# A change to a kernel

A Trainium2 kernel in Tile. Each change is traced through the code before it is run; then its result is given, and at the end why.

## The inputs

From the reference program:

~~~python
D_MODEL = 1024
BATCH = 1
SEQ = 256
DEPTH = 2
HEAD_DIM = 64
GRID_W = 64
Q_BLOCK = 128
EPS = 1e-6
NEG_BIG = -1e30
F_MIN = 1e-6
A_HEADS = 6
A_KV_HEADS = 2
ROPE_THETA = 10000.0
B_HEADS = 4
B_KEY_DIM = 64
B_CHUNK = 64
C_HEADS = 6
C_KV_HEADS = 2
C_BRANCHES = ((128, 1), (512, 4), (2048, 16))
D_FF = 2816
CONV_W = 3
A_W = A_HEADS * HEAD_DIM
B_W = B_HEADS * HEAD_DIM
B_K = B_HEADS * B_KEY_DIM
C_W = C_HEADS * HEAD_DIM
MIX_W = A_W + B_W + C_W
SPLITS = (A_W, A_KV_HEADS * HEAD_DIM, A_KV_HEADS * HEAD_DIM,
          B_K, B_K, B_K, B_W, B_W,
          C_W, C_KV_HEADS * HEAD_DIM, C_KV_HEADS * HEAD_DIM)
IN_W = sum(SPLITS)
CONV_CH = 512
CONV_K = 3
FOX_HEADS = 8
FOX_WIDTH = FOX_HEADS * HEAD_DIM
EVEN_IN = 3 * CONV_CH + 3 * FOX_WIDTH + FOX_HEADS
NSA_GROUPS = 4
NSA_HPG = 4
NSA_HEADS = NSA_GROUPS * NSA_HPG
NSA_WIDTH = NSA_HEADS * HEAD_DIM
NSA_KV = NSA_GROUPS * HEAD_DIM
CMP_LEN = 32
CMP_STRIDE = 16
SLC_LEN = 64
SLC_TOPN = 16
WINDOW = 512
SLC_QCHUNK = 16
def setup_inputs(seed=0):
    out = dict(first_inputs(seed))
    for name, value in second_inputs(seed + 1).items():
        if name != "x":
            out[name + "_2"] = value
    return out
def setup_inputs(seed=0):
    import zlib
    import numpy as np
    out = dict(_drawn_inputs(seed))
    spreads = {}
    factors = {'norm_g': 4.089,
     'a_q_norm': 8.0,
     'a_k_norm': 8.0,
     'b_out_norm': 8.0,
     'c_q_norm': 8.0,
     'c_k_norm': 8.0,
     'conv_b': 5.767,
     'ada_b_2': 5.015,
     'norm_g_2': 2.739,
     'even_q_g_2': 56.248,
     'even_k_g_2': 56.525,
     'odd_b_gate_2': 64.0,
     'odd_q_g_2': 47.817,
     'odd_k_g_2': 43.206,
     'odd_cmp_pos_2': 50.295,
     'rel_table_2': 26.28,
     'even_b_f_2': 30.912,
     'odd_cmp_w1_2': 3.312,
     'odd_cmp_w2_2': 2.738,
     'peer_w_q_2': 3.102,
     'peer_keys_2': 3.149,
     'peer_u_2': 3.807,
     'peer_v_2': 3.122}
    for name, (base, spread) in spreads.items():
        noise = np.random.default_rng([zlib.crc32(name.encode()), seed]).standard_normal(out[name].shape)
        drawn = base * np.exp(spread * noise) if base else spread * noise
        out[name] = jnp.asarray(drawn.astype(out[name].dtype))
    for name, factor in factors.items():
        out[name] = (out[name] * factor).astype(out[name].dtype)
    return out
~~~

## The kernel

This version passes the check below. Parts that the changes do not touch are left out, as marked.

~~~python
from contextlib import ExitStack
from itertools import chain
import math
import numpy as np
import concourse.bass as bass
import concourse.tile as tile
from concourse import mybir
from concourse.masks import make_identity
F32 = mybir.dt.float32
F32R = mybir.dt.float32r
BF16 = mybir.dt.bfloat16
I32 = mybir.dt.int32
# ... lines 13 to 15 left out
OP = mybir.AluOpType
AX = mybir.AxisListType
PSUM = bass.MemoryType.PSUM
S = 256
# ... lines 20 to 22 left out
NEG = -1e30
# ... lines 24 to 33 left out
SPINS = [0.8, 0.8, 0.7, 1.0]
# ... lines 35 to 104 left out
def _vectors(i):
    cols = []
    at = [0]
# ... lines 108 to 145 left out
def _constants():
# ... lines 147 to 190 left out
    oh = np.zeros((33, 384), np.float32)
# ... lines 192 to 198 left out
    nn = np.arange(15)[None, :]
# ... lines 200 to 237 left out
class Prog:
    def __init__(self, tc, A, out, first=0, last=8):
        self.tc, self.nc, self.A, self.out = tc, tc.nc, A, out
        self.first, self.last = first, last
# ... lines 242 to 247 left out
    def pool(self, name, bufs, space=None, side=None):
        kw = {}
        if space is not None:
            kw["space"] = space
        if side is not None:
            kw["side"] = side
        return self.tc.tile_pool(name=name, bufs=bufs, reuse_waits="tile", **kw)
    def vec(self, name, k=None):
        o, n = VEC[name]
        o -= self.vec0
        return self.vecs[:, o : o + n] if k is None else self.vecs[:, o + k : o + k + 1]
# ... lines 259 to 269 left out
    def beside(self, gens, spin):
        self.side += gens
        self.turn, self.spin = 0.0, spin
    def step(self):
# ... lines 274 to 278 left out
    def drain(self, pace=0.0):
        while self.side:
            n = len(self.side)
            self.step()
            self.background(pace)
            if len(self.side) == n:
                self.side.append(self.side.pop(0))
# ... lines 286 to 317 left out
    def psum(self, es, mm, mi, att):
        self.pn = getattr(self, "pn", 0) + 1
        if mm:
            self.mm = es.enter_context(self.pool(name=f"mm{self.pn}", bufs=mm, space=PSUM))
        if mi:
            self.mi = es.enter_context(self.pool(name=f"mi{self.pn}", bufs=mi, space=PSUM))
        if att:
            self.at = es.enter_context(self.pool(name=f"at{self.pn}", bufs=att, space=PSUM))
    def bank(self):
        return self.mm.tile([128, 512], F32, name="mm", tag="mm")
    def bank2(self):
        return self.bank().rearrange("p (a b)->p a b", a=2)
# ... lines 330 to 334 left out
    def mm3(self, ps, w, x, start, stop):
        nc = self.nc
        (wh, wl), (xh, xl) = w, x
        a = nc.tensor.matmul(ps, wh, xh, start=start, stop=False)
        nc.tensor.matmul(ps, wh, xl, start=False, stop=False)
        return a, nc.tensor.matmul(ps, wl, xh, start=False, stop=stop)
    def gemm(self, w, blocks, x, consume, kc=8, early=False):
        blocks = list(blocks)
        if early and self.pre is not None:
            n = min(EARLY, len(blocks))
            self.gemm_early(w, blocks[:n], consume)
            blocks = blocks[n:]
        for b in blocks:
            p = self.bank()[:, 0:S]
            self.gemm_block(p, w, b, x, kc)
            consume(b, p)
    def gemm_block(self, p, w, b, x, kc, first=True, last=True):
# ... lines 352 to 372 left out
    def gemm_v(self, w, hi, lo, V):
        nc = self.nc
        ps = [self.bank() for _ in range(2)]
        for i in range(4):
            raw = self.load(w[i].rearrange("p (k n)->p k n", n=512), [128, 2, 512])
            wh, wl = self.split(raw, [128, 2, 512])
            for q in range(2):
                k = 2 * i + q
                for tb in range(2):
                    t = slice(tb * 128, tb * 128 + 128)
                    self.mm3r(ps[tb], (hi[:, k, t], lo[:, k, t]), (wh[:, q, :], wl[:, q, :]), k == 0, k == 7)
            self.between()
        for tb in range(2):
            nc.scalar.copy(V[:, tb, :], ps[tb])
# ... lines 387 to 392 left out
        nc.scalar.activation(y, src, AF.Abs_reciprocal_sqrt, bias=self.eps[:P, 0:1], scale=inv_n)
# ... lines 394 to 400 left out
        self.nn = getattr(self, "nn", 0) + 1
# ... lines 402 to 430 left out
        ps = self.ssp.tile([128, 512], F32, name="ss", tag="ss")
# ... lines 432 to 437 left out
    def norm(self, l, which):
        nc = self.nc
        first = self.ahead is None
# ... lines 441 to 459 left out
    def residual(self, gate, nxt=None):
# ... lines 461 to 463 left out
        def consume(b, p):
# ... lines 465 to 479 left out
        ps = self.ssp.tile([128, 512], F32, name="ss", tag="ss")
        return ps[:nh, 0:S]
    def head_bc(self, rstd, nh, c):
        ps = self.mi.tile([128, 512], F32, name="mi", tag="mi")
        self.nc.tensor.matmul(ps[:, 0:S], self.selT[:nh, c, :], rstd, start=True, stop=True)
        return ps[:, 0:S]
    def probs_T(self, pool, P0, P1, causal):
        nc = self.nc
        pt = self.mi.tile([128, 2, S], F32, name="mi", tag="mi")
        T = pool.tile([128, 2, S], F32, name="PT", tag="PT", bufs=2)
# ... lines 490 to 500 left out
    def split_o(self, p, hi, lo, c):
        nc = self.nc
        nc.scalar.copy(hi[:, c, :], p)
        nc.vector.tensor_sub(lo[:, c, :], p, hi[:, c, :])
    def mixers(self, l):
        tc, nc, A = self.tc, self.nc, self.A
        self.norm(l, 0)
        with ExitStack() as es:
# ... lines 509 to 522 left out
            qg = big.tile([128, 8, S], F32, name="qg")
            V = big.tile([128, 2, 512], F32, name="V")
# ... lines 525 to 527 left out
            def consume(b, p):
                if b < 4:
                    nc.scalar.activation(f[:, b, :], p, AF.Sigmoid)
                elif b < 6:
                    for e in range(2):
                        h = 2 * (b - 4) + e
                        src = p[64 * e : 64 * e + 64, :]
# ... lines 535 to 548 left out
            oh, ol = self.pair(0)
            def attend(mixer):
                q0 = 4 * mixer
                vo = 384 * mixer
# ... lines 553 to 566 left out
                for c in range(3):
                    o = self.at.tile([128, S], F32, name="o", tag="o")
                    for hf in range(2):
                        yield
                        off = 64 * hf
                        h = 3 * hf + c
                        qT = qg[off : off + 64, q0 + c, :]
                        kT = qg[off : off + 64, q0 + 3, :]
                        sp = self.at.tile([128, 2, S], F32, name="s", tag="s", bufs=2)
                        Pm = wk.tile([128, 2, S], F32, name="P", tag="P")
                        st = wk.tile([128, 8], F32, name="st", tag="st")
                        for qb in range(2):
                            nc.tensor.matmul(sp[:, qb, :], qT[:, qb * 128 : qb * 128 + 128], kT, start=True, stop=True)
                        if mixer == 0:
                            nc.vector.tensor_reduce(out=st[:, 0:2], in_=sp, op=OP.max, axis=AX.X)
                            nc.vector.tensor_scalar(out=st[:, 2:4], in0=st[:, 0:2], scalar1=-0.125, scalar2=None, op0=OP.mult)
                            for qb in range(2):
                                nc.scalar.activation(Pm[:, qb, :], sp[:, qb, :], AF.Exp, bias=st[:, 2 + qb : 3 + qb],
                                                     scale=0.125, accum_out=st[:, 4 + qb : 5 + qb])
                        else:
                            for qb in range(2):
                                nc.vector.tensor_tensor_reduce(
                                    out=Pm[:, qb, :], in0=sp[:, qb, :], in1=dil[:, h, 128 - 128 * qb : 384 - 128 * qb],
                                    scale=1.0, scalar=NEG, op0=OP.add, op1=OP.max, accum_out=st[:, qb : qb + 1])
                            nc.vector.tensor_scalar(out=st[:, 2:4], in0=st[:, 0:2], scalar1=-1.0, scalar2=None, op0=OP.mult)
                            for qb in range(2):
                                nc.scalar.activation(Pm[:, qb, :], Pm[:, qb, :], AF.Exp, bias=st[:, 2 + qb : 3 + qb],
                                                     accum_out=st[:, 4 + qb : 5 + qb])
# ... lines 595 to 598 left out
                        T = self.probs_T(wk, Pm[:, 0, :], Pm[:, 1, :], False)
# ... lines 600 to 610 left out
            self.drain(DRAIN[l])
            gate = self.mod_part(l, 2)
            self.gemm(A[f"wout{l}"], range(8), (oh, ol), self.residual(gate, (l, 1) if self.last > 2 * l + 1 else None))
    def hgrn(self, l, big, wk, f, q, g, V, lev, oh, ol, after):
# ... lines 615 to 634 left out
        at = big.tile([128, 2, 4, S], F32, name="attn")
# ... lines 636 to 642 left out
                ps = self.mi.tile([128, 4, 128], F32, name="mi", tag="mi")
# ... lines 644 to 673 left out
                    ps = self.mi.tile([128, 4, 128], F32, name="mi", tag="mi")
# ... lines 675 to 680 left out
        for c in range(2):
            o = self.mi.tile([128, 512], F32, name="mi", tag="mi")[:, 0:S]
            for e in range(2):
                h = 2 * c + e
                for sb in range(2):
                    nc.tensor.matmul(o[64 * e : 64 * e + 64, :], V[:, sb, 128 + 64 * h : 192 + 64 * h], at[:, sb, h, :],
# ... lines 687 to 690 left out
            nc.vector.scalar_tensor_tensor(out=oc[:, c, :], in0=o, scalar=self.vec(f"bog{l}"), in1=g[:, c, :],
                                           op0=OP.mult, op1=OP.mult)
        rstd = self.rsqrt(wk, ss, 8, S, 1.0 / 64, "Kt")
        for c in range(2):
            bc = self.head_bc(rstd, 8, c)
            nc.vector.tensor_mul(oc[:, c, :], oc[:, c, :], bc)
            nc.scalar.copy(oh[:, 6 + c, :], oc[:, c, :])
            nc.vector.tensor_sub(ol[:, 6 + c, :], oc[:, c, :], oh[:, 6 + c, :])
    def ffn(self, l):
        tc, nc, A = self.tc, self.nc, self.A
        self.norm(l, 1)
        with ExitStack() as es:
            big = es.enter_context(self.pool(name=f"ffn{l}", bufs=1))
            wk = es.enter_context(self.pool(name=f"fwk{l}", bufs=2))
            acp = es.enter_context(self.pool(name=f"acc{l}", bufs=1, space=PSUM))
            ah = big.tile([128, NFF - NROW, S], F32R, name="ah")
            al = big.tile([128, NFF - NROW, S], F32R, name="al")
            cw = [self.vec(f"cw{l}{k}") for k in range(3)]
            cb = self.vec(f"cb{l}")
# ... lines 710 to 713 left out
            def consume(b, p):
# ... lines 715 to 717 left out
                nc.scalar.activation(y, p, AF.Identity, scale=cw[1][:, k : k + 1], bias=cb[:, k : k + 1])
                nc.vector.scalar_tensor_tensor(out=y[:, 1:S], in0=p[:, 0 : S - 1], scalar=cw[0][:, k : k + 1],
                                               in1=y[:, 1:S], op0=OP.mult, op1=OP.add)
                nc.vector.scalar_tensor_tensor(out=y[:, 0 : S - 1], in0=p[:, 1:S], scalar=cw[2][:, k : k + 1],
                                               in1=y[:, 0 : S - 1], op0=OP.mult, op1=OP.add)
                ys[e] = y
                if e == 1:
# ... lines 725 to 733 left out
                    nc.scalar.copy(h, y)
# ... lines 735 to 737 left out
            def down(j):
# ... lines 739 to 741 left out
                for k in range(8):
                    a, _ = self.mm3(accs[k], (w[0][:, k, :], w[1][:, k, :]), rows[j], j == 0 and k % 2 == 0, False)
# ... lines 744 to 747 left out
            self.gemm(A[f"wup{l}"], range(2 * NFF), self.h, consume, early=True)
            gate = self.mod_part(l, 5)
            add = self.residual(gate, (l + 1, 0) if l + 1 < self.last / 2 else None)
            for b in range(8):
                self.gemm_block(accs[b], A[f"wdn{l}"], b, (ah, al), NFF - NROW, first=False, last=b % 2 == 1)
                if b % 2 == 1:
                    add(b - 1, accs[b - 1])
                    add(b, accs[b])
    def even(self):
        tc, nc, A = self.tc, self.nc, self.A
        l = 2
        self.norm(l, 0)
        with ExitStack() as es:
            big = es.enter_context(self.pool(name="ev", bufs=1))
            wk = es.enter_context(self.pool(name="evw", bufs=2))
# ... lines 763 to 767 left out
            qg = big.tile([128, 8, S], F32, name="qg")
            V = big.tile([128, 2, 512], F32, name="V")
            oh, ol = self.pair(0)
            qs = big.tile([128, 1], F32, name="qs")
            nc.vector.tensor_scalar(out=qs, in0=self.vec("eqg"), scalar1=0.125, scalar2=None, op0=OP.mult)
            ss = self.head_ss(16)
            cu = {}
            def consume(b, p):
                if b < 8:
                    sq = wk.tile([128, S], F32, name="hsq", tag="hsq")
                    nc.scalar.activation(sq, p, AF.Square)
                    nc.scalar.activation(qg[:, b, :], p, AF.Copy, scale=(qs if b < 4 else self.vec("ekg")))
                    nc.tensor.matmul(ss, self.sel[:, b, 0:16], sq, start=(b == 0), stop=(b == 7))
                    return
                j, k = divmod(b - 8, 3)
                if k == 0:
                    u = wk.tile([128, S + 2], F32, name="cu", tag="cu")
                    nc.vector.memset(u[:, 0:2], 0.0)
                    nc.scalar.copy(u[:, 2:], p)
                    cu[0] = u
                elif k == 1:
# ... lines 789 to 791 left out
                    w = [self.vec(f"ecw{i}")[:, j : j + 1] for i in range(3)]
                    nc.scalar.activation(y, u[:, 2 : S + 2], AF.Copy, scale=w[2])
                    nc.vector.scalar_tensor_tensor(out=y, in0=u[:, 1 : S + 1], scalar=w[1], in1=y, op0=OP.mult, op1=OP.add)
                    nc.vector.scalar_tensor_tensor(out=y, in0=u[:, 0:S], scalar=w[0], in1=y, op0=OP.mult, op1=OP.add)
                    cu[1] = y
                else:
                    y = cu[1]
                    nc.vector.tensor_mul(y, y, p)
                    nc.scalar.copy(oh[:, j, :], y)
                    nc.vector.tensor_sub(ol[:, j, :], y, oh[:, j, :])
            def attend():
                rstd = self.rsqrt(big, ss, 16, S, 1.0 / 64, "rsh")
                for c in (4, 0, 5, 1, 6, 2, 7, 3):
                    bc = self.head_bc(rstd, 16, c)
                    nc.vector.tensor_mul(qg[:, c, :], qg[:, c, :], bc)
                for c in range(4):
                    o = self.at.tile([128, S], F32, name="o", tag="o")
                    for hf in range(2):
                        yield
                        off = 64 * hf
                        h = 2 * c + hf
                        qT = qg[off : off + 64, c, :]
                        kT = qg[off : off + 64, 4 + c, :]
                        sp = self.at.tile([128, 2, S], F32, name="s", tag="s", bufs=2)
                        Pm = wk.tile([128, 2, S], F32, name="P", tag="P")
                        st = wk.tile([128, 8], F32, name="st", tag="st")
                        for qb in range(2):
                            n = 128 + 128 * qb
                            t = slice(qb * 128, qb * 128 + 128)
                            a = nc.tensor.matmul(sp[:, qb, 0:n], qT[:, t], kT[:, 0:n], start=True, stop=False)
                            z = nc.tensor.matmul(sp[:, qb, 0:n], L2[:, h, t], R2[:, h, 0:n], start=False, stop=True)
# ... lines 823 to 825 left out
                            nc.vector.tensor_tensor_reduce(
                                out=Pm[:, qb, 0:n], in0=sp[:, qb, 0:n], in1=causal[:, S - n :], scale=1.0, scalar=NEG,
                                op0=OP.add, op1=OP.max, accum_out=st[:, qb : qb + 1])
                        nc.vector.tensor_scalar(out=st[:, 2:4], in0=st[:, 0:2], scalar1=-1.0, scalar2=None, op0=OP.mult)
                        for qb in range(2):
                            n = 128 + 128 * qb
                            nc.scalar.activation(Pm[:, qb, 0:n], Pm[:, qb, 0:n], AF.Exp, bias=st[:, 2 + qb : 3 + qb],
                                                 accum_out=st[:, 4 + qb : 5 + qb])
                        nc.vector.reciprocal(st[:, 6:8], st[:, 4:6])
                        for qb in range(2):
                            n = 128 + 128 * qb
                            nc.vector.tensor_scalar(out=Pm[:, qb, 0:n], in0=Pm[:, qb, 0:n], scalar1=st[:, 6 + qb : 7 + qb],
                                                    scalar2=None, op0=OP.mult)
                        T = self.probs_T(wk, Pm[:, 0, :], Pm[:, 1, :], True)
                        nc.tensor.matmul(o[off : off + 64, :], V[:, 0, 64 * h : 64 * h + 64], T[:, 0, :], start=True, stop=False)
                        nc.tensor.matmul(o[off : off + 64, 128:256], V[:, 1, 64 * h : 64 * h + 64], T[:, 1, 128:256],
                                         start=False, stop=True)
                    self.split_o(o, oh, ol, 4 + c)
            self.gemm(A["ewin"], range(8), self.h, consume, early=True)
            self.forget_gates(big, L2, R2)
            self.gemm_v(A["ewv"], *self.h, V)
            self.beside([attend()], SPINS[2])
            self.gemm(A["ewin"], range(8, 20), self.h, consume)
            self.drain(DRAIN[2])
            gate = self.mod_part(l, 2)
            self.gemm(A["ewout"], range(8), (oh, ol), self.residual(gate, (l, 1) if self.last > 5 else None))
    def forget_gates(self, big, L2, R2):
        nc, A = self.nc, self.A
# ... lines 854 to 857 left out
        nc.scalar.copy(wfh, wf)
        nc.vector.tensor_sub(wfl, wf, wfh)
        ps = self.bank2()
        fp = ps[0:8, 0, :]
        for k in range(8):
            self.mm3(fp, (wfh[:, k, :], wfl[:, k, :]), (self.h[0][:, k, :], self.h[1][:, k, :]), k == 0, k == 7)
        lf = big.tile([8, 6, S], F32, name="lf")
        z, a, e, u, w, cum = (lf[:, k, :] for k in range(6))
        nc.vector.tensor_scalar(out=z, in0=fp, scalar1=self.vec("ebf")[0:8], scalar2=None, op0=OP.add)
        nc.vector.tensor_scalar(out=a, in0=z, scalar1=-1.0, scalar2=None, op0=OP.mult)
        nc.vector.tensor_tensor(out=a, in0=a, in1=z, op=OP.max)
        nc.scalar.activation(e, a, AF.Exp, scale=-1.0)
        one = big.tile([8, S], F32, name="one")
        nc.vector.memset(one, 1.0)
        nc.scalar.activation(u, e, AF.Ln, bias=one[:, 0:1])
        nc.vector.tensor_scalar(out=w, in0=e, scalar1=-0.25, scalar2=1.0 / 3, op0=OP.mult, op1=OP.add)
        nc.vector.tensor_mul(w, w, e)
        nc.vector.scalar_tensor_tensor(out=w, in0=w, scalar=-0.5, in1=e, op0=OP.add, op1=OP.mult)
        nc.vector.scalar_tensor_tensor(out=w, in0=w, scalar=1.0, in1=e, op0=OP.add, op1=OP.mult)
# ... lines 877 to 881 left out
        nc.vector.tensor_tensor_scan(out=cum, data0=one, data1=z, initial=0.0, op0=OP.mult, op1=OP.add)
        nc.vector.tensor_scalar(out=a, in0=cum, scalar1=-1.0, scalar2=None, op0=OP.mult)
# ... lines 884 to 887 left out
    def odd(self):
        tc, nc, A = self.tc, self.nc, self.A
        l = 3
        self.norm(l, 0)
        with ExitStack() as es:
            big = es.enter_context(self.pool(name="od", bufs=1))
            wk = es.enter_context(self.pool(name="odw", bufs=2))
            phase = ExitStack()
            self.psum(phase, 4, 3, 0)
# ... lines 897 to 899 left out
            strip = big.tile([128, 16, S], F32, name="strip")
# ... lines 901 to 903 left out
            ps = self.mi.tile([128, 512], F32, name="mi", tag="mi")
# ... lines 905 to 908 left out
            with self.pool(name="odfl", bufs=1) as fp:
                flip = fp.tile([128, 128], F32, name="flip")
                nc.scalar.dma_start(flip, A["c_flip"])
                for k in range(8):
                    rows = fp.tile([128, 2, S], F32, name="rows", tag="rows", bufs=2)
                    nc.scalar.dma_start(rows, bass.AP(tensor=self.scratch.tensor, offset=self.scratch.offset + 768 * k,
                                                      ap=[[1, 128], [384, 2], [1, S]]))
                    ps = self.mi.tile([128, 512], F32, name="mi", tag="mi")
                    nc.tensor.matmul(ps, flip, rows, start=True, stop=True)
                    nc.scalar.copy(strip[:, 2 * k : 2 * k + 2, :], ps.rearrange("p (a b)->p a b", a=2))
            cmask = big.tile([128, 2, 15], F32, name="cmask")
            nc.scalar.dma_start(cmask, A["c_cmp"].rearrange("p (a b)->p a b", a=2))
            w1 = big.tile([128, 2, 16, 64], F32, name="w1")
            nc.scalar.dma_start(w1, A["ocw1"].rearrange("p (a b c)->p a b c", a=2, b=16))
            w2 = big.tile([64, 2, 64], F32, name="w2")
            nc.scalar.dma_start(w2, A["ocw2"].rearrange("p (a b)->p a b", a=2))
            kk = [big.tile([128, 4, S], F32, name=f"kk{i}") for i in range(2)]
            ks = big.tile([128, 2, S], F32, name="ks")
            kw = big.tile([128, 2, S], F32, name="kw")
            kcn = big.tile([128, 2, 16], F32, name="kcn")
            qg = big.tile([128, 8, S], F32, name="qg")
            V = big.tile([128, 2, 512], F32, name="V")
            oh, ol = self.pair(0)
            qs = big.tile([128, 1], F32, name="qs")
            nc.vector.tensor_scalar(out=qs, in0=self.vec("oqg"), scalar1=0.125, scalar2=None, op0=OP.mult)
            dst = [(ks, 0, "okg1"), (ks, 1, "okg1"), (kw, 0, "okg2"), (kw, 1, "okg2")]
            def consume(b, p):
                if b < 4:
                    t = kk[b // 2]
                    for e in range(2):
                        gi = 2 * (b % 2) + e
                        src = p[64 * e : 64 * e + 64, :]
                        nc.scalar.copy(t[0:64, gi, :], src)
                        nc.vector.tensor_copy(t[64:128, gi, 0 : S - 1], src[:, 1:S])
                    return
                n = b - 4
                sq = wk.tile([128, S], F32, name="hsq", tag="hsq")
                nc.scalar.activation(sq, p, AF.Square)
                if n < 4:
                    t, i, gname = dst[n]
                    nc.scalar.activation(t[:, i, :], p, AF.Copy, scale=self.vec(gname))
                else:
                    nc.scalar.activation(qg[:, n - 4, :], p, AF.Copy, scale=qs)
                nc.tensor.matmul(ss, self.sel[:, n, :], sq, start=(n == 0), stop=(n == 11))
            ss = self.head_ss(24)
            self.gemm(A["owin"], range(16), self.h, consume, early=True)
            wg = big.tile([128, 8, 48], F32, name="wg")
            nc.scalar.dma_start(wg, A["owg"].rearrange("p (k n)->p k n", n=48))
            wgh = big.tile([128, 8, 48], F32R, name="wgh")
            wgl = big.tile([128, 8, 48], F32R, name="wgl")
            nc.scalar.copy(wgh, wg)
            nc.vector.tensor_sub(wgl, wg, wgh)
            ps = self.bank2()
            for k in range(8):
                self.mm3(ps[0:48, 0, :], (wgh[:, k, :], wgl[:, k, :]), (self.h[0][:, k, :], self.h[1][:, k, :]), k == 0, k == 7)
            gt = big.tile([48, S], F32, name="gt")
            nc.scalar.activation(gt, ps[0:48, 0, :], AF.Sigmoid, bias=self.vec("obg")[0:48])
            gates = big.tile([128, 2, 48], F32, name="gates")
            ps = self.mi.tile([128, 512], F32, name="mi", tag="mi")
            for tb in range(2):
                nc.tensor.transpose(ps[:, 64 * tb : 64 * tb + 48], gt[:, tb * 128 : tb * 128 + 128], self.ident[0:48, 0:48])
            for tb in range(2):
                nc.vector.tensor_copy(gates[:, tb, :], ps[:, 64 * tb : 64 * tb + 48])
            vcx = big.tile([128, 4, 64], F32, name="vcx")
            nc.gpsimd.memset(vcx, 0.0)
            def compress():
                for kv in range(2):
                    ps = self.mi.tile([128, 512], F32, name="mi", tag="mi")
                    hp = ps[0:64, 0:60]
                    for c in range(16):
                        bl = wk.tile([128, 4, 15], F32, name="bl", tag="bl")
                        src = kk[kv][:, :, bass.DynSlice(2 * c, 15, step=16)]
                        nc.vector.tensor_scalar(out=bl, in0=src, scalar1=self.vec(f"pos{kv}", c), scalar2=None, op0=OP.add)
                        if c % 4 == 0:
                            yield
                        nc.tensor.matmul(hp, w1[:, kv, c, :], bl.rearrange("p a b->p (a b)"), start=(c == 0), stop=(c == 15))
                    hid = wk.tile([64, 64], F32, name="hid", tag="hid")
                    nc.vector.memset(hid, 0.0)
                    nc.scalar.activation(hid.rearrange("p (a b)->p a b", a=4)[:, :, 0:15],
                                         hp.rearrange("p (a b)->p a b", a=4), AF.Gelu_apprx_tanh)
                    if kv == 0:
                        p2 = self.mi.tile([128, 512], F32, name="mi", tag="mi")
                        sqp = wk.tile([64, 64], F32, name="csq", tag="csq")
                        nc.tensor.matmul(p2[0:64, 0:64], w2[:, 0, :], hid, start=True, stop=True)
                        nc.scalar.activation(sqp, p2[0:64, 0:64], AF.Square)
                        kcu = wk.tile([64, 64], F32, name="kcu", tag="kcu")
                        nc.vector.tensor_scalar(out=kcu, in0=p2[0:64, 0:64], scalar1=self.vec("okg0")[0:64], scalar2=None, op0=OP.mult)
                        p3 = self.mi.tile([128, 512], F32, name="mi", tag="mi")
                        nc.tensor.matmul(p3[0:64, 0:64], self.ones[0:64, 0:64], sqp, start=True, stop=True)
                        rc = self.rsqrt(wk, p3[0:64, 0:64], 64, 64, 1.0 / 64, "rsc")
                        nc.vector.tensor_mul(kcu, kcu, rc)
                        for gi in range(4):
                            nc.vector.tensor_copy(kcn[64 * (gi % 2) : 64 * (gi % 2) + 64, gi // 2, :], kcu[:, 16 * gi : 16 * gi + 16])
                    else:
                        for gi in range(4):
                            p2 = self.mi.tile([128, 512], F32, name="mi", tag="mi")
                            nc.tensor.matmul(p2[0:16, 0:64], hid[:, 16 * gi : 16 * gi + 16], w2[:, 1, :], start=True, stop=True)
                            nc.vector.tensor_copy(vcx[0:15, gi, :], p2[0:15, 0:64])
            def scale():
                rstd = self.rsqrt(wk, ss, 24, S, 1.0 / 64, "rsh")
                for n in range(12):
                    bc = self.head_bc(rstd, 24, n)
                    t = dst[n][0][:, dst[n][1], :] if n < 4 else qg[:, n - 4, :]
# ... lines 1012 to 1085 stand in the diff
        tc, nc, A = self.tc, self.nc, self.A
        l = 2 + i
        self.norm(l, 1)
        with ExitStack() as es:
            tail = es.enter_context(self.pool(name=f"pt{i}", bufs=1)).tile([128, NE - NH, S], F32, name="tail")
            q = tail[:, 0:8, :]
            def consume(b, p):
                nc.scalar.copy(q[:, b, :], p)
            self.gemm(A[f"pwq{i}"], range(8), self.h, consume, early=True)
            nc.scalar.dma_start(self.park[i], self.X.rearrange("p c t->p (c t)"))
            self.close_scratch()
            self.xs.close()
            H = es.enter_context(self.pool(name=f"pe{i}", bufs=1)).tile([128, NH, S], F32, name="H")
            es2 = ExitStack()
            wk = es2.enter_context(self.pool(name=f"pw{i}", bufs=1, side="right"))
            keys = wk.tile([128, S], F32, name="keys")
            nc.scalar.dma_start(keys, A[f"pk{i}"])
            def chunk(j, n=1):
                return H[:, j : j + n, :] if j < NH else tail[:, j - NH : j - NH + n, :]
            def pieces(j0, j1):
                out = []
                if j0 < min(j1, NH):
                    out.append((H[:, j0 : min(j1, NH), :], j0, min(j1, NH)))
                if max(j0, NH) < j1:
                    out.append((tail[:, max(j0, NH) - NH : j1 - NH, :], max(j0, NH), j1))
                return out
            ijg = wk.tile([128, 3, S], F32, name="ijg")
            tasks = self.topk_tasks(i, wk, wk, q, keys, ijg)
            n_top = sum(c for c, _ in tasks)
            half = len(tasks) // 2
            spent = 0.0
            def scatter(t0, n):
                ps = self.mi.tile([128, 4, 128], F32, name="mi", tag="mi")
                a = wk.tile([128, 4, 128], F32, name="ohi", tag="ohi", bufs=2)
                for t in range(4):
                    nc.scalar.activation(a[:, t, :], self.iotab, AF.Abs, bias=ijg[:, 0, t0 + t : t0 + t + 1])
                nc.scalar.activation(a, a, AF.Relu, bias=self.ones[:, 0:1], scale=-1.0)
                for t in range(4):
                    b = wk.tile([128, 128], F32, name="ohj", tag="ohj", bufs=2)
                    tt = slice(t0 + t, t0 + t + 1)
                    nc.vector.tensor_scalar(out=b, in0=self.iotab, scalar1=ijg[:, 1, tt], scalar2=ijg[:, 2, tt],
                                            op0=OP.is_equal, op1=OP.mult)
# ... lines 1128 to 1131 left out
                for hv, j0, j1 in pieces(n, NE):
                    nc.scalar.copy(hv[:, :, t0 : t0 + 4].rearrange("p j t->p t j"), ps[:, :, j0:j1])
            T = 0
            ps = None
            for j in range(NE):
                if j % 2 == 0:
                    ps = self.bank2()
                raw = self.load(A[f"pu{i}"][j].rearrange("p (k n)->p k n", n=128), [128, 8, 128])
                w = self.split(raw, [128, 8, 128])
                for k in range(8):
                    a, z = self.mm3(ps[:, j % 2, :], (w[0][:, k, :], w[1][:, k, :]),
# ... lines 1143 to 1146 left out
                while tasks and spent < n_top * (j + 1) / J_TOP:
                    cost, task = tasks.pop(0)
                    spent += cost
                    task()
                if j % 2 == 1:
                    hj = chunk(j - 1, 2)
                    if T < S:
                        nc.scalar.activation(hj[:, :, T:], ps[:, :, T:], AF.Gelu_apprx_tanh)
                    if T:
                        nc.scalar.activation(ps[:, :, 0:T], ps[:, :, 0:T], AF.Gelu_apprx_tanh)
                        nc.vector.tensor_mul(hj[:, :, 0:T], hj[:, :, 0:T], ps[:, :, 0:T])
                ready = S if not tasks else 128 if len(tasks) <= half else 0
                while T < min(ready, S * (j - J_W0) / (NE - 2.0 - J_W0)):
                    scatter(T, j + 1 if j % 2 == 1 else j)
                    T += 4
            while T < S:
                scatter(T, NE)
                T += 4
            es2.close()
            with ExitStack() as es3:
                self.xs = ExitStack()
                self.open_x(self.xs, self.park[i])
                wk = self.csp = es3.enter_context(self.pool(name=f"pz{i}", bufs=3))
                self.pace = 0.5
                acc = [self.bank2() for _ in range(4)]
                for j in range(NE):
# ... lines 1173 to 1176 left out
                    nc.scalar.copy(ph, chunk(j)[:, 0, :])
                    nc.vector.tensor_sub(pl, chunk(j)[:, 0, :], ph)
                    prev = None
                    for k in range(8):
                        a, _ = self.mm3(acc[k // 2][:, k % 2, :], (w[0][:, k, :], w[1][:, k, :]), (ph, pl),
# ... lines 1182 to 1188 left out
                add = self.residual(gate, (3, 0) if i == 0 and self.last > 6 else None)
                for k in range(8):
                    add(k, acc[k // 2][:, k % 2, :])
    def topk_tasks(self, i, big, wk, q, keys, ijg):
# ... lines 1193 to 1202 left out
        def heads(tb, h):
            def f():
                ps = self.mi.tile([128, 512], F32, name="mi", tag="mi")
                nc.tensor.matmul(ps[:, 0:S], q[:, h, tb * 128 : tb * 128 + 128], keys, start=True, stop=True)
# ... lines 1207 to 1216 left out
                nc.vector.tensor_tensor(out=c, in0=sv[:, 0, h, :].unsqueeze(2).to_broadcast([128, 16, 16]),
                                        in1=sv[:, 1, h, :].unsqueeze(1).to_broadcast([128, 16, 16]), op=OP.add)
# ... lines 1219 to 1224 left out
        def index(tb):
# ... lines 1226 to 1230 left out
        def lookup(p, hh):
            io = self.iotab[:, 0:16]
            eq = wk.tile([128, 2, 16, 16], BF16, name="eq", tag="eq", bufs=1)
            for e in range(2):
# ... lines 1235 to 1237 left out
                nc.vector.tensor_tensor(out=eq[:, e], in0=eq[:, e],
                                        in1=sif[:, p, h, :].unsqueeze(1).to_broadcast([128, 16, 16]), op=OP.mult)
            nc.vector.tensor_reduce(out=res[:, p, 32 * hh : 32 * hh + 32].rearrange("p (a b)->p a b", a=2),
                                    in_=eq, op=OP.add, axis=AX.X)
        def finish(tb):
            g = res[:, 2, :].rearrange("p (h k)->p h k", h=8)
            nc.vector.tensor_tensor(out=g, in0=cv, in1=cv[:, :, 0:1].to_broadcast([128, 8, 16]), op=OP.subtract)
            nc.scalar.activation(g, g, AF.Exp)
            nc.vector.tensor_reduce(out=sm[:, 0, :], in_=g, op=OP.add, axis=AX.X)
            nc.vector.reciprocal(sm[:, 1, :], sm[:, 0, :])
            nc.vector.tensor_tensor(out=g, in0=g, in1=sm[:, 1, :].unsqueeze(2).to_broadcast([128, 8, 16]), op=OP.mult)
            ps = self.mi.tile([128, 512], F32, name="mi", tag="mi")
            for k in range(3):
                nc.tensor.transpose(ps[:, 128 * k : 128 * k + 128], res[:, k, :], self.ident)
            for k in range(3):
                nc.scalar.activation(ijg[:, k, tb * 128 : tb * 128 + 128], ps[:, 128 * k : 128 * k + 128], AF.Copy,
                                     scale=-1.0 if k == 0 else 1.0)
        out = []
        for tb in range(2):
            out += [(4.2, heads(tb, h)) for h in range(8)]
            out.append((1.0, lambda tb=tb: index(tb)))
            out += [(2.0, lambda p=p, hh=hh: lookup(p, hh)) for p in range(2) for hh in range(4)]
            out.append((0.8, lambda tb=tb: finish(tb)))
# ... lines 1261 to 1268 left out
    def lower_bounds(self, pool):
        nc = self.nc
        lbt = pool.tile([128, 6, 4], F32, name="lbt")
        b0, b1 = self.vec("lb0"), self.vec("lb1")
# ... lines 1273 to 1276 left out
        nc.scalar.activation(lbt[:, 2:4, :], lbt[:, 2:4, :], AF.Exp)
        nc.vector.tensor_add(lbt[:, 4, :], lbt[:, 2, :], lbt[:, 3, :])
        nc.vector.reciprocal(lbt[:, 4, :], lbt[:, 4, :])
        nc.vector.tensor_mul(lbt[:, 5, :], lbt[:, 3, :], lbt[:, 4, :])
        nc.vector.tensor_scalar(out=lbt[:, 4, :], in0=lbt[:, 5, :], scalar1=-1.0, scalar2=1.0, op0=OP.mult, op1=OP.add)
        self.lower = [(lbt[:, 0, :], None), (lbt[:, 5, :], lbt[:, 4, :])]
    def build(self):
        tc, nc, A = self.tc, self.nc, self.A
        with ExitStack() as es:
            self.cp = es.enter_context(self.pool(name="const", bufs=1))
            self.ssp = es.enter_context(self.pool(name="ss", bufs=1, space=PSUM))
# ... lines 1288 to 1290 left out
            self.ident = cp.tile([128, 128], F32, name="ident")
# ... lines 1292 to 1298 left out
            make_identity(nc, self.ident)
# ... lines 1300 to 1307 left out
            layers = range(self.first // 2, (self.last + 1) // 2)
            self.ada = [(l, o) for l in layers for o in range(48)]
            self.xs, vs = ExitStack(), None
            for st in range(self.first, self.last):
                if vs is None or st == 4:
                    if vs is not None:
                        vs.close()
                    vs = ExitStack()
                    vp = vs.enter_context(self.pool(name=f"vec{st // 4}", bufs=1))
                    self.load_vectors(vp, st // 4)
                    if st < 4:
                        self.lower_bounds(vp)
                if st == self.first:
                    self.open_x(self.xs, A["xT"])
                    self.open_scratch()
                with ExitStack() as ws:
                    self.weights(ws, *WBUFS[st])
                    if st != 6:
                        self.psum(ws, *BANKS[st])
                    self.pace = PACE[st]
                    stages[st]()
                if st == 5 and self.last > 6:
# ... lines 1330 to 1333 left out
            self.xs.close()
            vs.close()
# ... lines 1336 to 1340 left out
    A = {}
# ... lines 1342 to 1344 left out
        A[name] = nc.dram_tensor(n, a.shape, mybir.dt.from_np(a.dtype), kind="ExternalInput").ap()
# ... lines 1346 to 1352 left out
~~~

## The check

Each version is built for the chip and then run in the instruction-level simulator with its race detector on. The run must end, and the outputs must be finite and agree with the reference within bounds. A version can fail by a data race, a semaphore race, a deadlock, NaN or inf, wrong values, a read of memory that it has not written, or a refusal by the build. The simulator fills memory that was never written with NaN and refuses most reads of bytes that still belong to an earlier tile. Tile gives a tile its slot at its first write; tiles of one tag take their slots in the order in which the code first writes them, while other ready work may be reordered; a deadlock over slots is found when the kernel is built.

## Change 1, to the kernel above

~~~diff
--- before.py
+++ after.py
@@ -1012,74 +1012,97 @@
                     nc.vector.tensor_mul(t, t, bc)
                     if n % 4 == 3:
                         yield
-            self.beside([scale(), compress()], SPINS[3])
-            self.gemm_v(A["owv"], *self.h, V)
-            self.drain()
-            phase.close()
-            self.psum(phase, 0, 0, 1)
             Pcs = [big.tile([128, 2, 128], F32, name=f"Pc{k}") for k in range(2)]
             for t in Pcs:
                 nc.gpsimd.memset(t, 0.0)
             ncm = (7, 15)
-            for c8 in range(8):
-                o = self.at.tile([128, S], F32, name="o", tag="o")
-                for hf in range(2):
-                    off = 64 * hf
-                    gi = 2 * (c8 // 4) + hf
-                    h = 4 * gi + c8 % 4
-                    gc = gi // 2
-                    r = slice(off, off + 64)
-                    qT = qg[r, c8, :]
-                    P = wk.tile([128, 2, 2, S], F32, name="P", tag="P")
-                    Pc = Pcs[hf]
-                    st = wk.tile([128, 3, 8], F32, name="st", tag="st")
-                    views = []
-                    for qb in range(2):
-                        n = 128 + 128 * qb
-                        t = slice(qb * 128, qb * 128 + 128)
-                        nn = ncm[qb]
-                        if qb == 0:
-                            sp = [self.at.tile([128, 2, S], F32, name="s", tag="s", bufs=4) for _ in range(2)]
-                        nc.tensor.matmul(sp[qb][:, 0, 0:n], qT[:, t], ks[r, gc, 0:n], start=True, stop=True)
-                        nc.tensor.matmul(sp[qb][:, 1, 0:n], qT[:, t], kw[r, gc, 0:n], start=True, stop=True)
-                        sc = sp[0][:, qb, 128:144]
-                        nc.tensor.matmul(sc, qT[:, t], kcn[r, gc, :], start=True, stop=True)
-                        bias = strip[:, h, S - n :]
-                        cb = strip[:, h, bass.DynSlice(159 - 128 * qb, nn, step=16)]
-                        for k, (dst_, src_, b_) in enumerate(((Pc[:, qb, 0:nn], sc[:, 0:nn], cb),
-                                                              (P[:, qb, 0, 0:n], sp[qb][:, 0, 0:n], bias),
-                                                              (P[:, qb, 1, 0:n], sp[qb][:, 1, 0:n], bias))):
-                            views.append((k, qb, dst_))
-                            nc.vector.tensor_tensor_reduce(out=dst_, in0=src_, in1=b_, scale=1.0, scalar=NEG,
-                                                           op0=OP.add, op1=OP.max, accum_out=st[:, k, qb : qb + 1])
-                    nc.vector.tensor_scalar(out=st[:, :, 2:4], in0=st[:, :, 0:2], scalar1=-1.0, scalar2=None, op0=OP.mult)
-                    for k, qb, v in views:
-                        nc.scalar.activation(v, v, AF.Exp, bias=st[:, k, 2 + qb : 3 + qb],
-                                             accum_out=st[:, k, 4 + qb : 5 + qb])
-                    nc.vector.reciprocal(st[:, :, 6:8], st[:, :, 4:6])
-                    nc.vector.tensor_mul(st[:, :, 6:8], st[:, :, 6:8],
-                                         gates[:, :, 3 * h : 3 * h + 3].rearrange("p q k->p k q"))
-                    for k, qb, v in views:
-                        w = st[:, k, 6 + qb : 7 + qb]
-                        if k:
-                            nc.vector.tensor_scalar(out=v, in0=v, scalar1=w, scalar2=None, op0=OP.mult)
-                        else:
-                            nc.vector.scalar_tensor_tensor(out=v, in0=v, scalar=w, in1=cmask[:, qb, 0 : ncm[qb]],
-                                                           op0=OP.mult, op1=OP.mult)
-                    T = wk.tile([128, 2, 512], F32, name="T", tag="T")
-                    for k in range(2):
-                        pt = self.at.tile([128, 512], F32, name="pt", tag="pt", bufs=2)
-                        for i, src in enumerate((P[:, 0, k, 0:128], P[:, 1, k, 0:128], P[:, 1, k, 128:256], Pc[:, k, :])):
-                            nc.tensor.transpose(pt[:, 128 * i : 128 * i + 128], src, self.ident)
+            live = {}
+            def weigh(h):
+                c8, hf = divmod(h, 2)
+                gi = 2 * (c8 // 4) + hf
+                h4 = 4 * gi + c8 % 4
+                gc = gi // 2
+                r = slice(64 * hf, 64 * hf + 64)
+                qT = qg[r, c8, :]
+                P = wk.tile([128, 2, 2, S], F32, name="P", tag="P")
+                Pc = Pcs[hf]
+                st = wk.tile([128, 3, 8], F32, name="st", tag="st")
+                views = []
+                sp = [self.at.tile([128, 2, S], F32, name="s", tag="s") for _ in range(2)]
+                for qb in range(2):
+                    n = 128 + 128 * qb
+                    t = slice(qb * 128, qb * 128 + 128)
+                    nn = ncm[qb]
+                    nc.tensor.matmul(sp[qb][:, 0, 0:n], qT[:, t], ks[r, gc, 0:n], start=True, stop=True)
+                    nc.tensor.matmul(sp[qb][:, 1, 0:n], qT[:, t], kw[r, gc, 0:n], start=True, stop=True)
+                    sc = sp[0][:, qb, 128:144]
+                    nc.tensor.matmul(sc, qT[:, t], kcn[r, gc, :], start=True, stop=True)
+                    bias = strip[:, h4, S - n :]
+                    cb = strip[:, h4, bass.DynSlice(159 - 128 * qb, nn, step=16)]
+                    for k, (dst_, src_, b_) in enumerate(((Pc[:, qb, 0:nn], sc[:, 0:nn], cb),
+                                                          (P[:, qb, 0, 0:n], sp[qb][:, 0, 0:n], bias),
+                                                          (P[:, qb, 1, 0:n], sp[qb][:, 1, 0:n], bias))):
+                        views.append((k, qb, dst_))
+                        nc.vector.tensor_tensor_reduce(out=dst_, in0=src_, in1=b_, scale=1.0, scalar=NEG,
+                                                       op0=OP.add, op1=OP.max, accum_out=st[:, k, qb : qb + 1])
+                nc.vector.tensor_scalar(out=st[:, :, 2:4], in0=st[:, :, 0:2], scalar1=-1.0, scalar2=None, op0=OP.mult)
+                for k, qb, v in views:
+                    nc.scalar.activation(v, v, AF.Exp, bias=st[:, k, 2 + qb : 3 + qb],
+                                         accum_out=st[:, k, 4 + qb : 5 + qb])
+                nc.vector.reciprocal(st[:, :, 6:8], st[:, :, 4:6])
+                nc.vector.tensor_mul(st[:, :, 6:8], st[:, :, 6:8],
+                                     gates[:, :, 3 * h4 : 3 * h4 + 3].rearrange("p q k->p k q"))
+                for k, qb, v in views:
+                    w = st[:, k, 6 + qb : 7 + qb]
+                    if k:
+                        nc.vector.tensor_scalar(out=v, in0=v, scalar1=w, scalar2=None, op0=OP.mult)
+                    else:
+                        nc.vector.scalar_tensor_tensor(out=v, in0=v, scalar=w, in1=cmask[:, qb, 0 : ncm[qb]],
+                                                       op0=OP.mult, op1=OP.mult)
+                live[h] = P, Pc
+            def collect(h):
+                c8, hf = divmod(h, 2)
+                gi = 2 * (c8 // 4) + hf
+                r = slice(64 * hf, 64 * hf + 64)
+                P, Pc = live.pop(h)
+                if hf == 0:
+                    live["o"] = self.ot.tile([128, S], F32, name="o", tag="o", bufs=1)
+                o = live["o"]
+                T = wk.tile([128, 2, 512], F32, name="T", tag="T")
+                for k in range(2):
+                    pt = self.ot.tile([128, 512], F32, name="pt", tag="pt", bufs=2)
+                    for i, src in enumerate((P[:, 0, k, 0:128], P[:, 1, k, 0:128], P[:, 1, k, 128:256], Pc[:, k, :])):
+                        nc.tensor.transpose(pt[:, 128 * i : 128 * i + 128], src, self.ident)
+                    if k == 0:
                         nc.scalar.copy(T[:, k, :], pt)
-                    nc.tensor.matmul(o[r, :], vcx[:, gi, :], T[:, :, 384:512], start=True, stop=False)
-                    for k in range(2):
-                        vo = 256 * k + 64 * gi
-                        nc.tensor.matmul(o[r, :], V[:, 0, vo : vo + 64], T[:, k, 0:256], start=False, stop=False)
-                        nc.tensor.matmul(o[r, 128:256], V[:, 1, vo : vo + 64], T[:, k, 256:384], start=False, stop=(k == 1))
-                self.split_o(o, oh, ol, c8)
+                    else:
+                        nc.vector.tensor_copy(T[:, k, :], pt)
+                nc.tensor.matmul(o[r, :], vcx[:, gi, :], T[:, :, 384:512], start=True, stop=False)
+                for k in range(2):
+                    vo = 256 * k + 64 * gi
+                    nc.tensor.matmul(o[r, :], V[:, 0, vo : vo + 64], T[:, k, 0:256], start=False, stop=False)
+                    nc.tensor.matmul(o[r, 128:256], V[:, 1, vo : vo + 64], T[:, k, 256:384], start=False, stop=(k == 1))
+                if hf == 1:
+                    self.split_o(o, oh, ol, c8)
+            def first():
+                weigh(0)
+                yield
+                weigh(1)
+                yield
             phase.close()
-            self.psum(es, 6, 0, 0)
+            self.at = es.enter_context(self.pool(name="ods", bufs=4, space=PSUM))
+            self.psum(phase, 2, 1, 0)
+            self.beside([scale(), compress(), first()], SPINS[3])
+            self.gemm_v(A["owv"], *self.h, V)
+            self.drain()
+            phase.close()
+            self.ot = phase.enter_context(self.pool(name="odo", bufs=1, space=PSUM))
+            for h in range(16):
+                if 0 < h < 15:
+                    weigh(h + 1)
+                collect(h)
+            phase.close()
+            self.psum(es, 3, 0, 0)
             gate = self.mod_part(l, 2)
             self.gemm(A["owout"], range(8), (oh, ol), self.residual(gate, (l, 1) if self.last > 7 else None))
     def peer(self, i):
~~~

### Trace

1. The diff, in order.
- a. The old `beside([scale(), compress()])`, `gemm_v`, `drain`, `phase.close()` and `psum(phase, 0, 0, 1)` are removed from before `Pcs`. `Pcs` and its memsets now come first.
- b. The score half becomes `weigh(h)`: tags `P` and `st` in `wk` (bufs 2), tag `s` in `self.at` without its own `bufs`, and `h` renamed `h4`. It reads `qg`, `ks`, `kw`, `kcn`, `strip`, `gates`, `cmask` and writes `Pcs[hf]`.
- c. The output half becomes `collect(h)`: tags `o` (1) and `pt` (2) in the new PSUM pool `self.ot`, tag `T`. The k=1 copy moves to VectorE.
- d. A new generator `first()` runs `weigh(0)`, `weigh(1)`.
- e. `phase.close()` comes before `gemm_v`. Pool `ods` (4) is opened on `es`, then `psum(phase, 2, 1, 0)`, then `beside([scale(), compress(), first()])`.
- f. Pool `odo` is opened, and the loop runs `weigh(h + 1)` before `collect(h)`.
- g. The last gemm gets `mm` 3 instead of 6.

2. PSUM banks, out of 8. Every tile here is at most 512 fp32 per partition, one bank.
- `gemm_v` phase: `ss` 1 + `ods` 4 + `mm` 2 + `mi` 1 = 8.
- Attention phase: `ss` 1 + `ods` 4 + `o` 1 + `pt` 2 = 8.
- Last gemm: `ss` 1 + `ods` 4 + `mm` 3 = 8.
All three fit exactly. `gemm_v` holds `ps = [self.bank() for _ in range(2)]`, two tiles in two slots. `between()` and `background()` are left out, so any bank they take cannot be counted.

3. The order of side work. The printed `drain` does:
`n = len(self.side)`, `self.step()`, `self.background(pace)`, `if len(self.side) == n: self.side.append(self.side.pop(0))`.
The body of `step` is left out. The rotation shows that `drain` advances the head generator once and moves it to the back if it did not end, so `drain` is round-robin. `between()` is left out; `gemm_v` calls it 4 times (`for i in range(4)`), and `SPINS[3]` is 1.0. About four steps therefore precede `drain`.

4. Yields per generator.
- `scale`: yields after n=3, 7, 11, and ends on step 4. Each n takes an `mi` tile in `head_bc`, read at once by `tensor_mul(t, t, bc)`.
- `compress`: per kv it yields at c=0, 4, 8, 12, each before that c's matmul. The kv=0 tail (`hid`, `p2`, `p3`, the copies into `kcn`) is emitted on step 5. It ends on step 9.
- `first`: step 1 is `weigh(0)`, step 2 is `weigh(1)`.

5. Who writes `kcn` before `weigh(0)` reads it? The reader is `nc.tensor.matmul(sc, qT[:, t], kcn[r, gc, :], ...)`. The only printed writer is `nc.vector.tensor_copy(kcn[...], kcu[...])`, on step 5 of `compress`.
- Pattern A, the four `between()` steps all advance the head without rotation: S1 to S4 finish `scale`. `drain` then holds [compress, first] and emits C1, rotates, and emits F1.
- - Pattern B, rotation in `between()` as well: S1, C1, F1, S2, C2, F2, S3, C3, and so on.
- Three steps or fewer on the head: `drain` still reaches F1 within its first round.
In each pattern `weigh(0)` is traced after at most C1, and `weigh(1)` after C2. `kcn` has no earlier write in program order. Tile draws dependencies from traced order, so the later copy is ordered after the read, not before it. Reaching C5 before `drain` would need nine steps out of four calls. The read of `kcn[0:64, 0, :]` takes unwritten bytes, if the kernel gets as far as running.

6. Does it build with one `mi` slot? `ps` of kv=0 is created on C1 and first written by the c=0 matmul, emitted on C2. It stays live through the matmuls of C2 to C5 and is released after the Gelu on C5.
- Pattern B: S3 is traced between C2 and C3 and creates four `bc` tiles of tag `mi`. Tiles of one tag are first written in code order, so `bc` (n=8) waits for the single slot, held by `ps`. The remaining writers of `ps` (c=4 to 15) need only `bl` and `w1`, and they are not first writes of that tag. `bl` rotates in 2 slots, each freed by its matmul. Tile may reorder ready work, so these matmuls can go ahead of the blocked `head_bc`, and the slot frees. F2 needs `s` slots 3 and 4, `P` and `st` slot 2, and holds no `mi`. No cycle is forced.
- Pattern A: `scale` ends before `ps` is written, so nothing competes.
- The tail: `p2` is first written from `hid` after the Gelu that releases `ps`. `p3` waits for the readers of `p2` (`Square`, the `kcu` scalar), which need nothing from `p3`. For kv=1 each `p2` is copied out before the next. One slot suffices for the chain.

7. One more possible cycle: the `kcn` copies on C5 wait for the reads in `weigh(0)` and `weigh(1)`. Those matmuls need `qg`, `ks`, `kw`. In pattern B, S3's multiplies touch `qg[:, 4:8]`, and `weigh(0)`, `weigh(1)` read `qg[r, 0, :]`. `p3` is released by `rsqrt` before the copies. The wait does not loop back to the `mi` slot.

8. Scaling order. `qg[:, 0, :]` is scaled at n=4, on S2. In pattern B, F1 precedes S2 and would use an unnormalised q, a wrong value that lies behind the unwritten `kcn`. In pattern A this does not arise.

9. The pipelined loop. h=0: `collect(0)` only. h=1: `weigh(2)`, `collect(1)`. h=14: `weigh(15)`, `collect(14)`. h=15: `collect(15)`. `weigh(2)` writes `Pcs[0]` after `collect(0)` has read it, while `Pcs[1]` waits for `collect(1)`; parity keeps them apart. `P` has at most two live tiles in 2 slots. `live["o"]` is set at even h and read at the next odd h. Indices `gi`, `h4`, `gc` match the old `gi`, `h`, `gc`: h=15 gives c8=7, hf=1, gi=3, h4=15.

10. New operands. `nc.vector.tensor_copy(T[:, 1, :], pt)` reads fp32 PSUM on VectorE, which the Trainium skill, page "PSUM — Partial Sum Buffer", lists as allowed. The two k values use separate `pt` tiles, hence separate banks for ScalarE and VectorE. `ss` lives in `self.ssp`, which `phase.close()` does not touch, so `rsqrt(wk, ss, ...)` still reads valid data. `vcx` and `V` are read only in `collect`, after `drain`.

11. Weighing. The banks fit and the loop is sound. A slot deadlock on the single `mi` bank is possible through the interleaving or unseen background work, and it would be met first, at the build, but the printed lines do not force it. The read of `kcn` in `weigh(0)` before its copies follows from the rotation on every pattern traced. It should be reported at that matmul as a read of memory not yet written or still owned by an earlier tile, ahead of any NaN reaching an output. The forecast is that read.

Verdict before the run: it reads memory that it has not written, or goes out of bounds (chance of passing: 7 in 100).

### Result

The version read memory that it had not written, or went out of bounds.

~~~text
RuntimeError: Attempt to read data for sbuf tensor kcn_21164 (id: 2894) accessed memory that's potentially conflicting with
  - H_10650 (line 1121, 
~~~

## Trying a fix

Step 5 found this fault: the conflict on sbuf tensor `kcn_21164` is `weigh` reading `kcn` before `compress()` writes it, on bytes formerly of `H_10650` (line 1121; the message is cut there). Step 8's early `qg` read is the same slip; one ordered generator supplies both orders.

~~~diff
--- before.py
+++ after.py
@@ -1093,5 +1093,5 @@
             self.at = es.enter_context(self.pool(name="ods", bufs=4, space=PSUM))
             self.psum(phase, 2, 1, 0)
-            self.beside([scale(), compress(), first()], SPINS[3])
+            self.beside([chain(scale(), compress(), first())], SPINS[3])
             self.gemm_v(A["owv"], *self.h, V)
             self.drain()
~~~

`chain` traces all of `scale()` before `compress()`, and both before `weigh(0)`, so every read of `qg`, `ks`, `kw` and `kcn` has its writes before it however `drain` rotates. The 8 banks stay as counted, and the single `mi` slot now serves one user after another. The bodies of `step` and `background` are left out; a slot or race fault in the later loop could still show, but the printed order gives none. Chance of passing: 88 in 100.

The patched version passed the check.

The run confirms that tracing `scale()`, then `compress()`, then `first()` passes the check; the patched version was not run on a chip. It cures the fault and keeps both early `weigh` calls in the side work. It also fixes the mutual order of `scale` and `compress`, which the fault did not require. The `kcn` reads in `first` needed only step C5 of `compress` before them, and its `qg` reads only step S2 of `scale`. The run does not show how the left-out `step` spaces the steps, nor how much of `first` still falls beside `gemm_v`.

## Why change 1 failed

The rule comes from the code: generators in separate entries of a `beside` list are advanced in turns by `drain`, and a read waits only for writes traced before it. Each read of the consumer therefore has to be traced after the line that writes what it reads. Before the change the score matmuls stood after `self.drain()`, which ran `scale` and `compress` to their ends.

A chip would be harmed too (not run): the matmul would take stale bytes as compressed keys.

The trace in hindsight. Step 5 decided it, through the rotation of step 3.

Step 5's "after at most C1, and `weigh(1)` after C2" holds for its patterns, but they assume at most one step per `between()`, and those bodies are left out. With five steps on the head, `drain` emits C2 before F1 and C3 before F2, still ahead of C5. Only after eight steps on the head (S1 to S4, C1 to C4) would `drain` itself emit C5 before F1. Steps 2, 3 and 6 also rested on left-out lines.

The failing version built and ran, which settles its single `mi` slot and the 8 banks; the patched version passed with the same pools. Step 8's early read of `qg[:, 0, :]` arises in pattern B and not in pattern A, and the left-out bodies decide between them. The failing run stopped before showing any unscaled value, so the fix's "the same slip" is not shown by a run.

To carry over. When a consumer is added as a generator to a `beside` list that is advanced in turns, count the yields of each producer up to its writing line and check that the consumer's first read of that data is traced after it. List order alone does not give that order.
